# A change to a kernel

A Trainium2 kernel in Tile for eight cores. Each change is traced through the code before it is run; then its result is given, and at the end why.

## The reference

~~~python
import jax, jax.numpy as jnp
from jax import lax
import numpy as np
D_MODEL = 1024
BATCH = 1
SEQ = 256
DEPTH = 2
N_MIXERS = 2
N_HEADS = 16
HEAD_DIM = D_MODEL // N_HEADS
MOBA_BLOCK = 256
MOBA_TOPK = 3
Q_CHUNK = 128
POOL_WINDOWS = (2, 4, 8, 16)
N_POOL_GROUPS = len(POOL_WINDOWS)
POOL_GROUP_DIM = D_MODEL // N_POOL_GROUPS
D_FF = ((8 * D_MODEL // 3 + 127) // 128) * 128
N_ATTN_LAYERS = (DEPTH + N_MIXERS - 1) // N_MIXERS
N_POOL_LAYERS = DEPTH // N_MIXERS
EPS = 1e-6
NEG = -1e30
kernel_name = "hybrid_moba_pool_macaron"
def rmsnorm(x, g):
    xf = x.astype(jnp.float32)
    y = xf * lax.rsqrt(jnp.mean(xf * xf, axis=-1, keepdims=True) + EPS)
    return (y * g.astype(jnp.float32)).astype(x.dtype)
def swiglu(h, w_gate, w_up, w_down):
    return (jax.nn.silu(h @ w_gate) * (h @ w_up)) @ w_down
def alibi_slopes(n_heads):
    return jnp.exp2(-8.0 * jnp.arange(1, n_heads + 1, dtype=jnp.float32) / n_heads)
def moba_attention(h, w_qkv, w_o):
    B, S, D = h.shape
    H, dh, BS = N_HEADS, HEAD_DIM, MOBA_BLOCK
    qkv = h @ w_qkv
    q, k, v = jnp.split(qkv, 3, axis=-1)
    q = q.reshape(B, S, H, dh).astype(jnp.float32) * (dh ** -0.5)
    k = k.reshape(B, S, H, dh).astype(jnp.float32)
    v = v.reshape(B, S, H, dh).astype(jnp.float32)
    nb = -(-S // BS)
    pad = nb * BS - S
    k_pad = jnp.pad(k, ((0, 0), (0, pad), (0, 0), (0, 0)))
    v_pad = jnp.pad(v, ((0, 0), (0, pad), (0, 0), (0, 0)))
    k_blk = k_pad.reshape(B, nb, BS, H, dh).transpose(0, 3, 1, 2, 4)
    v_blk = v_pad.reshape(B, nb, BS, H, dh).transpose(0, 3, 1, 2, 4)
    k_mean = jnp.mean(k_blk, axis=3)
    slopes = alibi_slopes(H)
    n_sel = min(MOBA_TOPK, nb)
    b_ix = jnp.arange(B)[:, None, None, None]
    h_ix = jnp.arange(H)[None, None, :, None]
    def chunk(ci):
        t0 = ci * Q_CHUNK
        qc = lax.dynamic_slice_in_dim(q, t0, Q_CHUNK, axis=1)
        tpos = t0 + jnp.arange(Q_CHUNK, dtype=jnp.int32)
        j = t0 // BS
        gate = jnp.einsum('bchd,bhnd->bchn', qc, k_mean)
        gate = jnp.where(jnp.arange(nb) < j, gate, NEG)
        _, sel = lax.top_k(gate, n_sel)
        valid = jnp.arange(n_sel) < j
        kg = k_blk[b_ix, h_ix, sel]
        vg = v_blk[b_ix, h_ix, sel]
        kpos_sel = sel[..., None] * BS + jnp.arange(BS, dtype=jnp.int32)
        dist_sel = (tpos[None, :, None, None, None] - kpos_sel).astype(jnp.float32)
        s_sel = jnp.einsum('bchd,bchksd->bchks', qc, kg)
        s_sel = s_sel - slopes[None, None, :, None, None] * dist_sel
        s_sel = jnp.where(valid[None, None, None, :, None], s_sel, NEG)
        k_own = lax.dynamic_slice_in_dim(k_pad, j * BS, BS, axis=1)
        v_own = lax.dynamic_slice_in_dim(v_pad, j * BS, BS, axis=1)
        kpos_own = j * BS + jnp.arange(BS, dtype=jnp.int32)
        dist_own = tpos[:, None] - kpos_own[None, :]
        s_own = jnp.einsum('bchd,bshd->bchs', qc, k_own)
        s_own = s_own - slopes[None, None, :, None] * dist_own.astype(jnp.float32)[None, :, None, :]
        s_own = jnp.where((dist_own >= 0)[None, :, None, :], s_own, NEG)
        scores = jnp.concatenate([s_sel.reshape(B, Q_CHUNK, H, n_sel * BS), s_own], axis=-1)
        p = jax.nn.softmax(scores, axis=-1)
        p_sel = p[..., :n_sel * BS].reshape(B, Q_CHUNK, H, n_sel, BS)
        o = (jnp.einsum('bchks,bchksd->bchd', p_sel, vg)
             + jnp.einsum('bchs,bshd->bchd', p[..., n_sel * BS:], v_own))
        return o
    outs = lax.map(chunk, jnp.arange(S // Q_CHUNK, dtype=jnp.int32))
    o = outs.transpose(1, 0, 2, 3, 4).reshape(B, S, D).astype(h.dtype)
    return o @ w_o
def pool_mixer(h, w_pool, scale):
    B, S, D = h.shape
    G = POOL_GROUP_DIM
    hf = h.astype(jnp.float32)
    csum = jnp.concatenate([jnp.zeros((B, 1, D), jnp.float32), lax.cumsum(hf, axis=1)], axis=1)
    t = jnp.arange(S, dtype=jnp.int32)
    groups = []
    for g, w in enumerate(POOL_WINDOWS):
        c = csum[:, :, g * G:(g + 1) * G]
        lo = jnp.maximum(t + 1 - w, 0)
        win_sum = c[:, 1:] - c[:, lo]
        cnt = jnp.minimum(t + 1, w).astype(jnp.float32)
        groups.append(win_sum / cnt[None, :, None] - hf[:, :, g * G:(g + 1) * G])
    y = jnp.stack(groups, axis=2).astype(h.dtype)
    y = jnp.einsum('bsgc,gce->bsge', y, w_pool).reshape(B, S, D)
    return y * scale
def setup_float32(seed: int = 0) -> dict:
    key = jax.random.key(0)
    ks = jax.random.split(key, 11)
    f32 = jnp.float32
    x = jax.random.normal(ks[0], (BATCH, SEQ, D_MODEL), f32)
    ln_gains = 1.0 + 0.02 * jax.random.normal(ks[1], (DEPTH, 3, D_MODEL), f32)
    ffn_w_gate = jax.random.normal(ks[2], (DEPTH, 2, D_MODEL, D_FF), f32) * D_MODEL ** -0.5
    ffn_w_up = jax.random.normal(ks[3], (DEPTH, 2, D_MODEL, D_FF), f32) * D_MODEL ** -0.5
    ffn_w_down = jax.random.normal(ks[4], (DEPTH, 2, D_FF, D_MODEL), f32) * D_FF ** -0.5
    attn_w_qkv = jax.random.normal(ks[5], (N_ATTN_LAYERS, D_MODEL, 3 * D_MODEL), f32) * D_MODEL ** -0.5
    attn_w_o = jax.random.normal(ks[6], (N_ATTN_LAYERS, D_MODEL, D_MODEL), f32) * D_MODEL ** -0.5
    pool_w = jax.random.normal(ks[7], (N_POOL_LAYERS, N_POOL_GROUPS, POOL_GROUP_DIM, POOL_GROUP_DIM), f32) * POOL_GROUP_DIM ** -0.5
    pool_scale = 1.0 + 0.1 * jax.random.normal(ks[8], (N_POOL_LAYERS, D_MODEL), f32)
    final_gain = 1.0 + 0.02 * jax.random.normal(ks[9], (D_MODEL,), f32)
    return {"x": x, "ln_gains": ln_gains, "ffn_w_gate": ffn_w_gate, "ffn_w_up": ffn_w_up,
            "ffn_w_down": ffn_w_down, "attn_w_qkv": attn_w_qkv, "attn_w_o": attn_w_o,
            "pool_w": pool_w, "pool_scale": pool_scale, "final_gain": final_gain}
def reference_float32(x, ln_gains, ffn_w_gate, ffn_w_up, ffn_w_down, attn_w_qkv, attn_w_o, pool_w, pool_scale, final_gain):
    for i in range(DEPTH):
        h = rmsnorm(x, ln_gains[i, 0])
        x = x + 0.5 * swiglu(h, ffn_w_gate[i, 0], ffn_w_up[i, 0], ffn_w_down[i, 0])
        h = rmsnorm(x, ln_gains[i, 1])
        m = i // N_MIXERS
        if i % N_MIXERS == 0:
            x = x + moba_attention(h, attn_w_qkv[m], attn_w_o[m])
        else:
            x = x + pool_mixer(h, pool_w[m], pool_scale[m])
        h = rmsnorm(x, ln_gains[i, 2])
        x = x + 0.5 * swiglu(h, ffn_w_gate[i, 1], ffn_w_up[i, 1], ffn_w_down[i, 1])
    return rmsnorm(x, final_gain)
_drawn_inputs = setup_float32
def setup_float32(seed=0):
    import zlib
    import numpy as np
    out = dict(_drawn_inputs(seed))
    spreads = {}
    factors = {}
    for name, (base, spread) in spreads.items():
        noise = np.random.default_rng([zlib.crc32(name.encode()), seed]).standard_normal(out[name].shape)
        drawn = base * np.exp(spread * noise) if base else spread * noise
        out[name] = __import__('jax').numpy.asarray(drawn.astype(out[name].dtype))
    for name, factor in factors.items():
        out[name] = (out[name] * factor).astype(out[name].dtype)
    return out
def setup_inputs():
    return {k: jnp.asarray(v).astype(jnp.bfloat16) for k, v in setup_float32(0).items()}
def reference(**inputs):
    out = reference_float32(**{k: v.astype(jnp.float32) for k, v in inputs.items()})
    return jax.tree.map(lambda v: v.astype(jnp.bfloat16), out)
~~~

## The kernel

This version passes the check below.

~~~python
import numpy as np
from concourse import mybir
import concourse.bass as bass
AX = ("core_a", "core_b", "hbm")
D, S, DFF, F = 1024, 256, 2816, 352
EPS = 1e-6
BF = mybir.dt.bfloat16
FP = mybir.dt.float32
ACT = mybir.ActivationFunctionType
ALU = mybir.AluOpType
ENG = mybir.EngineType
def input_shard_spec():
    return {
        "x": (None, None, AX),
        "ln_gains": (None, None, AX),
        "ffn_w_gate": (None, None, None, AX),
        "ffn_w_up": (None, None, None, AX),
        "ffn_w_down": (None, None, AX, None),
        "attn_w_o": (None, None, AX),
        "pool_w": (None, ("core_a", "core_b"), None, "hbm"),
        "pool_scale": (None, AX),
        "final_gain": (AX,),
    }
def _alibi_table():
    q = np.arange(128)[:, None]
    k = np.arange(256)[None, :]
    dist = 128 + q - k
    t = np.zeros((8, 128, 2, 256), np.float32)
    for c in range(8):
        for i in range(2):
            slope = np.float32(2.0 ** (-8.0 * (2 * c + i + 1) / 16))
            t[c, :, i, :] = np.where(dist >= 0, -slope * dist.astype(np.float32), np.float32(-1e30))
    return t
def _pool_table(np_bf):
    t = np.arange(128)[:, None]
    tp = np.arange(128)[None, :]
    out = np.zeros((8, 128, 3, 128), np.float32)
    for c in range(8):
        w = (2, 4, 8, 16)[c // 2]
        d = tp - t
        inwin = (d >= 0) & (d < w)
        out[c, :, 0, :] = np.where(inwin, 1.0 / np.minimum(tp + 1, w), 0.0) - (d == 0)
        out[c, :, 1, :] = np.where(inwin, 1.0 / w, 0.0) - (d == 0)
        d2 = d + 128
        out[c, :, 2, :] = np.where((d2 >= 0) & (d2 < w), 1.0 / w, 0.0)
    return out.astype(np_bf)
def kernel(tc, ins, outs):
    nc = tc.nc
    np_bf = mybir.dt.np(BF) if hasattr(mybir.dt, "np") else None
    if np_bf is None:
        import ml_dtypes
        np_bf = ml_dtypes.bfloat16
    ident_np = np.eye(128, dtype=np.float32)
    t_alibi = nc.inline_tensor(_alibi_table(), name="alibi_tab")
    t_pool = nc.inline_tensor(_pool_table(np_bf), name="pool_tab")
    t_idb = nc.inline_tensor(np.concatenate([ident_np, 0.5 * ident_np], 1).astype(np_bf), name="ident_tab")
    t_idf = nc.inline_tensor(ident_np, name="identf_tab")
    out = outs[0]
    with tc.sbuf_pool(name="sb", bufs=1) as sb, tc.psum_pool(name="ps", bufs=1) as ps:
        cnt = [0]
        ROT = dict(snd=3, s=1, pr=2, dgs=2, ptb=2, o=2, sq=2, xg=4, res=4, resg=4, dg=2, rb=4, gs=2, sl=2, s2=2, a=2,
                   ms=4, rc=4, ot=2, sf=2, junk=2, ssrow=4)
        def T(shape, dt, nm):
            cnt[0] += 1
            if nm in ROT:
                return sb.tile(shape, dt, name=f"{nm}_{cnt[0]}", tag=nm, bufs=ROT[nm])
            return sb.tile(shape, dt, name=f"{nm}_{cnt[0]}")
        def P(shape, tag, dt=FP, bufs=1):
            cnt[0] += 1
            return ps.tile(shape, dt, name=f"p{tag}_{cnt[0]}", tag=tag, bufs=bufs)
        pid = nc.sync.partition_id()
        idb = T([128, 256], BF, "idb")
        idf = T([128, 128], FP, "idf")
        ident, halfid = idb[:, 0:128], idb[:, 128:256]
        onesf = T([128, 128], FP, "onesf")
        onesb = T([128, 1], BF, "onesb")
        mhalf = T([128, 1], FP, "mhalf")
        ones1 = T([1, 128], BF, "ones1")
        xin = [T([128, 128], BF, "xin") for _ in range(2)]
        grow = T([8, 128], BF, "grow")
        gfrow = T([1, 128], BF, "gfrow")
        gcol = T([128, 8], FP, "gcol")
        psg = T([128, 1], FP, "psg")
        gfb = T([128, 128], FP, "gfb")
        alibi = T([128, 2, 256], FP, "alibi")
        pmat = T([128, 3, 128], BF, "pmat")
        wg = [T([128, 8, 384], BF, f"wg{f}") for f in range(4)]
        wu = [T([128, 8, 384], BF, f"wu{f}") for f in range(4)]
        wd = [T([128, 3, 1024], BF, f"wd{f}") for f in range(4)]
        wqkv = T([128, 8, 3, 128], BF, "wqkv")
        wo = T([128, 8, 128], BF, "wo")
        wpool = T([128, 2, 128], BF, "wpool")
        RX = [[T([128, 8, 128], BF, f"rx{n}") for _ in range(2)] for n in range(6)]
        RS = [[T([8, 128], BF, f"rs{n}") for _ in range(2)] for n in range(6)]
        RA = [[T([128, 8, 128], BF, f"ra{n}") for _ in range(2)] for n in range(4)]
        RO = [T([128, 8, 128], BF, "ro") for _ in range(2)]
        RF = [T([128, 8, 65], FP, "rf") for _ in range(2)]
        recvs = [t[:] for g in RX + RS + RA for t in g] + [t[:] for t in RO + RF]
        dma = nc.sync.dma_start
        dma(out=xin[0][:], in_=ins["x"][0, 0:128, :])
        nc.scalar.dma_start(out=idb[:], in_=t_idb[:, :])
        dma(out=xin[1][:], in_=ins["x"][0, 128:256, :])
        nc.scalar.dma_start(out=grow[0:6, :], in_=ins["ln_gains"][:, :, :].rearrange("l i f -> (l i) f"))
        nc.scalar.dma_start(out=grow[6:7, :], in_=ins["pool_scale"][:, :])
        nc.scalar.dma_start(out=idf[:], in_=t_idf[:, :])
        def load_ffn(f):
            l, i = f // 2, f % 2
            g = ins["ffn_w_gate"][l, i].rearrange("(k p) f -> p k f", p=128)
            u = ins["ffn_w_up"][l, i].rearrange("(k p) f -> p k f", p=128)
            for q in range(4):
                dma(out=wg[f][:, 2 * q:2 * q + 2, 0:F], in_=g[:, 2 * q:2 * q + 2, :])
                if f == 0:
                    dma(out=wu[f][:, 2 * q:2 * q + 2, 0:F], in_=u[:, 2 * q:2 * q + 2, :])
            if f != 0:
                for q in range(4):
                    dma(out=wu[f][:, 2 * q:2 * q + 2, 0:F], in_=u[:, 2 * q:2 * q + 2, :])
            for kt in range(3):
                n = 128 if kt < 2 else 96
                dma(out=wd[f][0:n, kt, :], in_=ins["ffn_w_down"][l, i, kt * 128:kt * 128 + n, :])
        load_ffn(0)
        wq_src = ins["attn_w_qkv"][0].rearrange("(k p) f -> p k f", p=128)
        for j in range(3):
            for q in range(2):
                dma(out=wqkv[:, 4 * q:4 * q + 4, j, :], in_=wq_src[:, 4 * q:4 * q + 4, bass.ds(pid * 128 + j * 1024, 128)])
        dma(out=alibi[:], in_=t_alibi[bass.ds(pid, 1)].rearrange("o p a b -> (o p) a b"))
        dma(out=wo[:], in_=ins["attn_w_o"][0].rearrange("(k p) f -> p k f", p=128))
        load_ffn(1)
        load_ffn(2)
        dma(out=wpool[:], in_=ins["pool_w"][0, 0].rearrange("(k p) f -> p k f", p=128))
        dma(out=pmat[:], in_=t_pool[bass.ds(pid, 1)].rearrange("o p a b -> (o p) a b"))
        dma(out=gfrow[:], in_=ins["final_gain"][:].unsqueeze(0))
        load_ffn(3)
        nc.vector.memset(onesf[:], 1.0)
        nc.vector.memset(onesb[:], 1.0)
        nc.vector.memset(ones1[:], 1.0)
        nc.vector.memset(mhalf[:], -0.5)
        for f in range(4):
            nc.vector.memset(wg[f][:, :, F:384], 0.0)
            nc.vector.memset(wu[f][:, :, F:384], 0.0)
        pid_pe = nc.tensor.partition_id()
        grp2 = nc.tensor.snap((pid_pe // 2) * 2) if hasattr(nc.tensor, "snap") else (pid_pe // 2) * 2
        groups = [list(range(8))]
        with tc.collective(replica_groups=groups, shared_outs=recvs, sems=36) as cc, \
                tc.manual_schedule(engines={ENG.PE, ENG.Activation, ENG.DVE, ENG.Pool}):
            sem_i = [0]
            def bcast(dst, src, **kw):
                s = cc.sems[sem_i[0]]
                sem_i[0] += 1
                inc = cc.remote_dma_broadcast_einops(dst, src, remote_sem=s, **kw)
                cc.wait_inc(s, inc, acquire=[dst])
            res = [None, None]
            resg = [None, None]
            rcol = [None, None]
            rbc = [None, None]
            def publish(n, h):
                sq = T([128, 128], BF, "sq")
                nc.scalar.activation(out=sq[:], in_=res[h][:], func=ACT.Square)
                p = P([1, 128], "m", bufs=2)
                nc.tensor.matmul(p[:], lhsT=onesb[:], rhs=sq[:], start=True, stop=True)
                row = T([1, 128], BF, "ssrow")
                nc.vector.tensor_copy(out=row[:], in_=p[:])
                bcast(RS[n][h][:], row[:], repeat="R p f -> S (R p) f")
            def new_x(n, h, p, col, addg):
                xg = T([128, 128], BF, "xg")
                nc.vector.scalar_tensor_tensor(out=xg[:], in0=p, scalar=col, in1=addg, op0=ALU.mult, op1=ALU.add)
                bcast(RX[n][h][:], xg[:], repeat="R p f -> S p R f")
            def prep_resg(n, h):
                rg = T([128, 128], FP, "resg")
                nc.vector.tensor_scalar(out=rg[:], in0=res[h][:], scalar1=gcol[:, n:n + 1], scalar2=None, op0=ALU.mult)
                resg[h] = rg
            def start_x(h):
                p = P([128, 128], "s", dt=BF, bufs=2)
                nc.tensor.transpose(p[:], xin[h][:], ident)
                r = T([128, 128], FP, "res")
                xg = T([128, 128], BF, "xg")
                nc.vector.tensor_scalar(out=xg[:], in0=p[:], scalar1=gcol[:, 0:1], scalar2=None, op0=ALU.mult)
                bcast(RX[0][h][:], xg[:], repeat="R p f -> S p R f")
                nc.vector.tensor_copy(out=r[:], in_=p[:])
                res[h] = r
                publish(0, h)
            def rstd_a(n, h):
                p = P([128, 1], "m", bufs=2)
                nc.tensor.matmul(p[:], lhsT=RS[n][h][:], rhs=onesb[0:8, :], start=True, stop=True)
                v = T([128, 1], FP, "ms")
                nc.vector.tensor_scalar(out=v[:], in0=p[:], scalar1=1.0 / D, scalar2=EPS, op0=ALU.mult, op1=ALU.add)
                rc = T([128, 1], FP, "rc")
                nc.gpsimd.tensor_tensor(out=rc[:], in0=v[:], in1=mhalf[:], op=ALU.pow)
                rcol[h] = rc
            def rstd_b(n, h):
                dg = T([128, 128], FP, "dg")
                nc.vector.tensor_scalar(out=dg[:], in0=idf[:], scalar1=rcol[h][:], scalar2=None, op0=ALU.mult)
                p = P([128, 128], "m", bufs=2)
                nc.tensor.matmul(p[:], lhsT=onesf[:], rhs=dg[:], start=True, stop=True)
                rb = T([128, 128], FP, "rb")
                nc.scalar.activation(out=rb[:], in_=p[:], func=ACT.Copy)
                rbc[h] = rb
            def ffn_gu(f, n, h):
                x = RX[n][h]
                G = P([128, 3, 128], "g")
                U = P([128, 3, 128], "u")
                a = T([128, 3, 128], BF, "a")
                def mm(dst, w, m):
                    for k in range(8):
                        nc.tensor.matmul(dst[:, m, :], lhsT=w[:, k, m * 128:(m + 1) * 128], rhs=x[:, k, :], start=k == 0, stop=k == 7)
                mm(G, wg[f], 0)
                rstd_a(n, h)
                yield
                mm(G, wg[f], 1)
                yield
                rstd_b(n, h)
                mm(G, wg[f], 2)
                rb3 = rbc[h][:].unsqueeze(1).to_broadcast([128, 3, 128])
                gs = T([128, 3, 128], BF, "gs")
                nc.vector.tensor_tensor(out=gs[:], in0=G[:], in1=rb3, op=ALU.mult)
                sl = T([128, 3, 128], BF, "sl")
                nc.scalar.activation(out=sl[:], in_=gs[:], func=ACT.Silu)
                s2 = T([128, 3, 128], BF, "s2")
                nc.vector.tensor_tensor(out=s2[:], in0=sl[:], in1=rb3, op=ALU.mult)
                yield
                for m in range(3):
                    mm(U, wu[f], m)
                    nc.vector.tensor_tensor(out=a[:, m, :], in0=U[:, m, :], in1=s2[:, m, :], op=ALU.mult)
                    yield
                yield a
            def ffn_down(f, h, a):
                snd = T([128, 8, 128], BF, "snd")
                for half in range(2):
                    d = P([128, 4, 128], f"d{half}")
                    for jj in range(4):
                        j = half * 4 + jj
                        for kt in range(3):
                            n = 128 if kt < 2 else 96
                            nc.tensor.matmul(d[:, jj, :], lhsT=wd[f][0:n, kt, j * 128:(j + 1) * 128], rhs=a[0:n, kt, :], start=kt == 0, stop=kt == 2)
                    if half == 0:
                        nc.scalar.activation(out=snd[:, 0:4, :], in_=d[:], func=ACT.Copy)
                    else:
                        nc.vector.tensor_copy(out=snd[:, 4:6, :], in_=d[:, 0:2, :])
                        nc.scalar.activation(out=snd[:, 6:8, :], in_=d[:, 2:4, :], func=ACT.Copy)
                bcast(RA[f][h][:], snd[:], rearrange="R P S F -> S P R F")
            def ffn_sum(f, n, h):
                p = P([128, 128], "s", bufs=2)
                for r in range(8):
                    nc.tensor.matmul(p[:], lhsT=halfid, rhs=RA[f][h][:, r, :], start=r == 0, stop=r == 7)
                new_x(n, h, p[:], gcol[:, n:n + 1], resg[h][:])
                r2 = T([128, 128], FP, "res")
                nc.vector.tensor_tensor(out=r2[:], in0=p[:], in1=res[h][:], op=ALU.add)
                res[h] = r2
                publish(n, h)
            kT = T([128, 256], BF, "kT")
            vv = [T([128, 128], BF, "v") for _ in range(2)]
            qT = [T([128, 128], BF, "qT") for _ in range(2)]
            def attn_qkv(n, h):
                x = RX[n][h]
                pq = P([128, 3, 128], "g")
                for j in (0, 1):
                    for k in range(8):
                        nc.tensor.matmul(pq[:, j, :], lhsT=wqkv[:, k, j, :], rhs=x[:, k, :], start=k == 0, stop=k == 7)
                    if j == 0:
                        rstd_a(n, h)
                rstd_b(n, h)
                for k in range(8):
                    nc.tensor.matmul(pq[:, 2, :], lhsT=x[:, k, :], rhs=wqkv[:, k, 2, :], start=k == 0, stop=k == 7)
                nc.vector.tensor_tensor(out=qT[h][:], in0=pq[:, 0, :], in1=rbc[h][:], op=ALU.mult)
                nc.vector.tensor_tensor(out=kT[:, h * 128:(h + 1) * 128], in0=pq[:, 1, :], in1=rbc[h][:], op=ALU.mult)
                nc.scalar.activation(out=vv[h][:], in_=pq[:, 2, :], func=ACT.Copy, scale=rcol[h][:])
            def attn_core(h):
                nk = 128 * (h + 1)
                s = T([128, 2, 256], FP, "s")
                mx = T([128, 2], FP, "mx")
                nmx = T([128, 2], FP, "nmx")
                sm = T([128, 2], FP, "sm")
                rr = T([128, 2], FP, "rr")
                pr = T([128, 2, 256], BF, "pr")
                dgs = T([128, 2, 128], BF, "dgs")
                pss = []
                for i in range(2):
                    p = P([128, 256], "d%d" % i)
                    nc.tensor.matmul(p[:, 0:nk], lhsT=qT[h][64 * i:64 * i + 64, :], rhs=kT[64 * i:64 * i + 64, 0:nk], start=True, stop=True)
                    pss.append(p)
                for i in range(2):
                    nc.vector.scalar_tensor_tensor(out=s[:, i, 0:nk], in0=pss[i][:, 0:nk], scalar=0.125, in1=alibi[:, i, 256 - nk:256], op0=ALU.mult, op1=ALU.add)
                    nc.vector.tensor_reduce(out=mx[:, i:i + 1], in_=s[:, i, 0:nk], axis=mybir.AxisListType.X, op=ALU.max)
                    nc.vector.tensor_scalar(out=nmx[:, i:i + 1], in0=mx[:, i:i + 1], scalar1=-1.0, scalar2=None, op0=ALU.mult)
                    nc.scalar.activation(out=pr[:, i, 0:nk], in_=s[:, i, 0:nk], func=ACT.Exp, bias=nmx[:, i:i + 1], accum_out=sm[:, i:i + 1])
                for i in range(2):
                    nc.vector.reciprocal(out=rr[:, i:i + 1], in_=sm[:, i:i + 1])
                    nc.vector.tensor_scalar(out=dgs[:, i, :], in0=ident, scalar1=rr[:, i:i + 1], scalar2=None, op0=ALU.mult)
                pt = P([128, 4, 128], "u")
                ptb = T([128, 4, 128], BF, "ptb")
                po = P([128, 128], "s", bufs=2)
                for i in range(2):
                    for b in range(h + 1):
                        nc.tensor.matmul(pt[:, 2 * i + b, :], lhsT=pr[:, i, b * 128:(b + 1) * 128], rhs=dgs[:, i, :], start=True, stop=True)
                    nc.vector.tensor_copy(out=ptb[:, 2 * i:2 * i + h + 1, :], in_=pt[:, 2 * i:2 * i + h + 1, :])
                for i in range(2):
                    for b in range(h + 1):
                        nc.tensor.matmul(po[64 * i:64 * i + 64, :], lhsT=vv[b][:, 64 * i:64 * i + 64], rhs=ptb[:, 2 * i + b, :], start=b == 0, stop=b == h)
                ot = T([128, 128], BF, "ot")
                nc.vector.tensor_copy(out=ot[:], in_=po[:])
                bcast(RO[h][:], ot[:], repeat="R p f -> S p R f")
            def attn_out(n, h):
                p = P([128, 128], "s", bufs=2)
                for k in range(8):
                    nc.tensor.matmul(p[:], lhsT=wo[:, k, :], rhs=RO[h][:, k, :], start=k == 0, stop=k == 7)
                new_x(n, h, p[:], gcol[:, n:n + 1], resg[h][:])
                r2 = T([128, 128], FP, "res")
                nc.vector.tensor_tensor(out=r2[:], in0=p[:], in1=res[h][:], op=ALU.add)
                res[h] = r2
                publish(n, h)
            zz = [T([128, 128], BF, "z") for _ in range(2)]
            def pool_mix(n, h):
                x = RX[n][h]
                p = P([128, 128], "s", bufs=2)
                for k in range(2):
                    nc.tensor.matmul(p[:], lhsT=x[:, bass.ds(grp2 + k, 1), :].rearrange("p o f -> p (o f)"), rhs=wpool[:, k, :], start=k == 0, stop=k == 1)
                rstd_a(n, h)
                nc.scalar.activation(out=zz[h][:], in_=p[:], func=ACT.Copy, scale=rcol[h][:])
                p2 = P([128, 128], "s", bufs=2)
                nc.tensor.matmul(p2[:], lhsT=zz[h][:], rhs=pmat[:, h, :], start=True, stop=h == 0)
                if h:
                    nc.tensor.matmul(p2[:], lhsT=zz[0][:], rhs=pmat[:, 2, :], start=False, stop=True)
                new_x(n + 1, h, p2[:], psg[:], resg[h][:])
                r2 = T([128, 128], FP, "res")
                nc.vector.scalar_tensor_tensor(out=r2[:], in0=p2[:], scalar=gcol[:, 6:7], in1=res[h][:], op0=ALU.mult, op1=ALU.add)
                res[h] = r2
                publish(n + 1, h)
            def last_down(f, h, a):
                snd = T([128, 8, 128], BF, "snd")
                for half in range(2):
                    d = P([128, 4, 128], f"d{half}")
                    for kt in range(3):
                        n = 128 if kt < 2 else 96
                        nc.tensor.matmul(d[:].rearrange("p a b -> p (a b)"), lhsT=a[0:n, kt, :], rhs=wd[f][0:n, kt, half * 512:half * 512 + 512], start=kt == 0, stop=kt == 2)
                    nc.scalar.activation(out=snd[:, 4 * half:4 * half + 2, :], in_=d[:, 0:2, :], func=ACT.Copy)
                    nc.vector.tensor_copy(out=snd[:, 4 * half + 2:4 * half + 4, :], in_=d[:, 2:4, :])
                bcast(RA[f][h][:], snd[:], rearrange="R P S F -> S P R F")
            def last_sum(f, h):
                p = P([128, 128], "s", bufs=2)
                nc.tensor.matmul(p[:], lhsT=res[h][:], rhs=idf[:], start=True, stop=False)
                for r in range(8):
                    nc.tensor.matmul(p[:], lhsT=halfid, rhs=RA[f][h][:, r, :], start=False, stop=r == 7)
                sf = T([128, 65], FP, "sf")
                junk = T([128, 128], BF, "junk")
                nc.vector.tensor_tensor(out=sf[:, 0:64].bitcast(BF), in0=p[:], in1=gfb[:], op=ALU.mult)
                nc.scalar.activation(out=junk[:], in_=p[:], func=ACT.Square, accum_out=sf[:, 64:65])
                bcast(RF[h][:], sf[:], repeat="R p f -> S p R f")
            def last_norm(h):
                ms = T([128, 1], FP, "ms")
                v = T([128, 1], FP, "ms")
                rc = T([128, 1], FP, "rc")
                o = T([128, 1024], BF, "o")
                ss = RF[h][:, :, 64:65].rearrange("p r o -> p (r o)")
                xb = RF[h][:].rearrange("p r f -> p (r f)").bitcast(BF).rearrange("p (r f) -> p r f", r=8)
                nc.vector.tensor_reduce(out=ms[:], in_=ss, axis=mybir.AxisListType.X, op=ALU.add)
                nc.vector.tensor_scalar(out=v[:], in0=ms[:], scalar1=1.0 / D, scalar2=EPS, op0=ALU.mult, op1=ALU.add)
                nc.gpsimd.tensor_tensor(out=rc[:], in0=v[:], in1=mhalf[:], op=ALU.pow)
                ov = o[:].rearrange("p (r f) -> p r f", r=8)
                nc.vector.tensor_scalar(out=ov[:, 0:5], in0=xb[:, 0:5, 0:128], scalar1=rc[:], scalar2=None, op0=ALU.mult)
                nc.scalar.activation(out=ov[:, 5:8], in_=xb[:, 5:8, 0:128], func=ACT.Copy, scale=rc[:])
                dma(out=out[0, h * 128:(h + 1) * 128, :], in_=o[:])
            pt = P([128, 8], "m", dt=BF, bufs=2)
            nc.tensor.transpose(pt[:, 0:7], grow[0:7, :], ident[0:7, 0:7])
            nc.vector.tensor_copy(out=gcol[:, 0:7], in_=pt[:, 0:7])
            start_x(0)
            start_x(1)
            nc.vector.tensor_tensor(out=psg[:], in0=gcol[:, 6:7], in1=gcol[:, 5:6], op=ALU.mult)
            def run_ffn(f, n, prev_tail, last=False, b_pre=None):
                pass
            def drive(g, steps):
                r = None
                for _ in range(steps):
                    r = next(g)
                return r
            def ffn_pair(f, n, nn, mid_a=None, last=False):
                prep_resg(nn, 0) if not last else None
                g = ffn_gu(f, n, 0)
                drive(g, 5)
                if mid_a:
                    mid_a()
                drive(g, 1)
                a = drive(g, 1)
                (last_down if last else ffn_down)(f, 0, a)
                prep_resg(nn, 1) if not last else None
                g = ffn_gu(f, n, 1)
                drive(g, 5)
                if last:
                    last_sum(f, 0)
                else:
                    ffn_sum(f, nn, 0)
                drive(g, 1)
                a = drive(g, 1)
                (last_down if last else ffn_down)(f, 1, a)
            ffn_pair(0, 0, 1)
            prep_resg(2, 0)
            attn_qkv(1, 0)
            ffn_sum(0, 1, 1)
            prep_resg(2, 1)
            attn_core(0)
            attn_qkv(1, 1)
            attn_out(2, 0)
            attn_core(1)
            ffn_pair(1, 2, 3, mid_a=lambda: attn_out(2, 1))
            ffn_pair(2, 3, 4, mid_a=lambda: ffn_sum(1, 3, 1))
            prep_resg(5, 0)
            pool_mix(4, 0)
            ffn_sum(2, 4, 1)
            prep_resg(5, 1)
            pg = P([128, 128], "m", bufs=2)
            nc.tensor.matmul(pg[:], lhsT=ones1[:], rhs=gfrow[:], start=True, stop=True)
            nc.scalar.activation(out=gfb[:], in_=pg[:], func=ACT.Copy)
            ffn_pair(3, 5, None, mid_a=lambda: pool_mix(4, 1), last=True)
            last_norm(0)
            last_sum(3, 1)
            last_norm(1)
~~~

## The check

Each version is built for the chip and then run in the instruction-level simulator with its race detector on. The run must end, and the outputs must be finite and agree with the reference within bounds. A version can fail by a data race, a semaphore race, a deadlock, NaN or inf, wrong values, a read of memory that it has not written, or a refusal by the build. The simulator fills memory that was never written with NaN and refuses most reads of bytes that still belong to an earlier tile. Tile gives a tile its slot at its first write; tiles of one tag take their slots in the order in which the code first writes them, while other ready work may be reordered; a deadlock over slots is found when the kernel is built.

## Change 1, to the kernel above

~~~diff
--- before.py
+++ after.py
@@ -29,7 +29,7 @@
     for c in range(8):
         for i in range(2):
             slope = np.float32(2.0 ** (-8.0 * (2 * c + i + 1) / 16))
-            t[c, :, i, :] = np.where(dist >= 0, -slope * dist.astype(np.float32), np.float32(-1e30))
+            t[c, :, i, :] = np.where(dist >= 0, -8 * slope * dist.astype(np.float32), np.float32(-8e30))
     return t
 def _pool_table(np_bf):
     t = np.arange(128)[:, None]
@@ -77,10 +77,13 @@
         mhalf = T([128, 1], FP, "mhalf")
         ones1 = T([1, 128], BF, "ones1")
         xin = [T([128, 128], BF, "xin") for _ in range(2)]
-        grow = T([8, 128], BF, "grow")
+        grow = T([6, 128], BF, "grow")
+        prow = T([1, 128], BF, "prow")
+        warm = T([128, 1], FP, "warm")
         gfrow = T([1, 128], BF, "gfrow")
         gcol = T([128, 8], FP, "gcol")
         psg = T([128, 1], FP, "psg")
+        pscol = T([128, 1], FP, "pscol")
         gfb = T([128, 128], FP, "gfb")
         alibi = T([128, 2, 256], FP, "alibi")
         pmat = T([128, 3, 128], BF, "pmat")
@@ -96,13 +99,13 @@
         RO = [T([128, 8, 128], BF, "ro") for _ in range(2)]
         RF = [T([128, 8, 65], FP, "rf") for _ in range(2)]
         recvs = [t[:] for g in RX + RS + RA for t in g] + [t[:] for t in RO + RF]
+        nc.vector.memset(mhalf[:], -0.5)
         dma = nc.sync.dma_start
         dma(out=xin[0][:], in_=ins["x"][0, 0:128, :])
         nc.scalar.dma_start(out=idb[:], in_=t_idb[:, :])
+        dma(out=grow[:], in_=ins["ln_gains"][:, :, :].rearrange("l i f -> (l i) f"))
         dma(out=xin[1][:], in_=ins["x"][0, 128:256, :])
-        nc.scalar.dma_start(out=grow[0:6, :], in_=ins["ln_gains"][:, :, :].rearrange("l i f -> (l i) f"))
-        nc.scalar.dma_start(out=grow[6:7, :], in_=ins["pool_scale"][:, :])
-        nc.scalar.dma_start(out=idf[:], in_=t_idf[:, :])
+        nc.scalar.activation(out=warm[:], in_=mhalf[:], func=ACT.Silu)
         def load_ffn(f):
             l, i = f // 2, f % 2
             g = ins["ffn_w_gate"][l, i].rearrange("(k p) f -> p k f", p=128)
@@ -125,18 +128,19 @@
         dma(out=alibi[:], in_=t_alibi[bass.ds(pid, 1)].rearrange("o p a b -> (o p) a b"))
         dma(out=wo[:], in_=ins["attn_w_o"][0].rearrange("(k p) f -> p k f", p=128))
         load_ffn(1)
+        dma(out=prow[:], in_=ins["pool_scale"][:, :])
         load_ffn(2)
         dma(out=wpool[:], in_=ins["pool_w"][0, 0].rearrange("(k p) f -> p k f", p=128))
         dma(out=pmat[:], in_=t_pool[bass.ds(pid, 1)].rearrange("o p a b -> (o p) a b"))
         dma(out=gfrow[:], in_=ins["final_gain"][:].unsqueeze(0))
         load_ffn(3)
+        nc.vector.memset(onesb[:], 1.0)
         nc.vector.memset(onesf[:], 1.0)
-        nc.vector.memset(onesb[:], 1.0)
         nc.vector.memset(ones1[:], 1.0)
-        nc.vector.memset(mhalf[:], -0.5)
         for f in range(4):
-            nc.vector.memset(wg[f][:, :, F:384], 0.0)
-            nc.vector.memset(wu[f][:, :, F:384], 0.0)
+            (nc.vector if f == 0 else nc.gpsimd).memset(wg[f][:, :, F:384], 0.0)
+            (nc.vector if f == 0 else nc.gpsimd).memset(wu[f][:, :, F:384], 0.0)
+        nc.vector.tensor_copy(out=idf[:], in_=ident)
         pid_pe = nc.tensor.partition_id()
         grp2 = nc.tensor.snap((pid_pe // 2) * 2) if hasattr(nc.tensor, "snap") else (pid_pe // 2) * 2
         groups = [list(range(8))]
@@ -196,41 +200,51 @@
                 rbc[h] = rb
             def ffn_gu(f, n, h):
                 x = RX[n][h]
-                G = P([128, 3, 128], "g")
-                U = P([128, 3, 128], "u")
+                G = P([128, 2, 128], "g")
+                G2 = P([128, 4, 128], "d0")
+                U = P([128, 2, 128], "u")
+                U2 = P([128, 4, 128], "d1")
                 a = T([128, 3, 128], BF, "a")
+                gs = T([128, 3, 128], BF, "gs")
+                sl = T([128, 3, 128], BF, "sl")
+                s2 = T([128, 3, 128], BF, "s2")
                 def mm(dst, w, m):
                     for k in range(8):
-                        nc.tensor.matmul(dst[:, m, :], lhsT=w[:, k, m * 128:(m + 1) * 128], rhs=x[:, k, :], start=k == 0, stop=k == 7)
-                mm(G, wg[f], 0)
-                rstd_a(n, h)
-                yield
-                mm(G, wg[f], 1)
+                        nc.tensor.matmul(dst, lhsT=w[:, k, m * 128:(m + 1) * 128], rhs=x[:, k, :], start=k == 0, stop=k == 7)
+                def gate(src, lo, hi):
+                    rb = rbc[h][:].unsqueeze(1).to_broadcast([128, hi - lo, 128])
+                    nc.vector.tensor_tensor(out=gs[:, lo:hi, :], in0=src, in1=rb, op=ALU.mult)
+                    nc.scalar.activation(out=sl[:, lo:hi, :], in_=gs[:, lo:hi, :], func=ACT.Silu)
+                    nc.vector.tensor_tensor(out=s2[:, lo:hi, :], in0=sl[:, lo:hi, :], in1=rb, op=ALU.mult)
+                mm(G[:, 0, :], wg[f], 0)
                 yield
                 rstd_b(n, h)
-                mm(G, wg[f], 2)
-                rb3 = rbc[h][:].unsqueeze(1).to_broadcast([128, 3, 128])
-                gs = T([128, 3, 128], BF, "gs")
-                nc.vector.tensor_tensor(out=gs[:], in0=G[:], in1=rb3, op=ALU.mult)
-                sl = T([128, 3, 128], BF, "sl")
-                nc.scalar.activation(out=sl[:], in_=gs[:], func=ACT.Silu)
-                s2 = T([128, 3, 128], BF, "s2")
-                nc.vector.tensor_tensor(out=s2[:], in0=sl[:], in1=rb3, op=ALU.mult)
+                mm(G[:, 1, :], wg[f], 1)
                 yield
-                for m in range(3):
-                    mm(U, wu[f], m)
-                    nc.vector.tensor_tensor(out=a[:, m, :], in0=U[:, m, :], in1=s2[:, m, :], op=ALU.mult)
-                    yield
+                gate(G[:], 0, 2)
+                mm(G2[:, 0, :], wg[f], 2)
+                yield
+                gate(G2[:, 0:1, :], 2, 3)
+                mm(U[:, 0, :], wu[f], 0)
+                yield
+                mm(U[:, 1, :], wu[f], 1)
+                nc.vector.tensor_tensor(out=a[:, 0:2, :], in0=U[:], in1=s2[:, 0:2, :], op=ALU.mult)
+                yield
+                mm(U2[:, 0, :], wu[f], 2)
+                nc.vector.tensor_tensor(out=a[:, 2, :], in0=U2[:, 0, :], in1=s2[:, 2, :], op=ALU.mult)
                 yield a
-            def ffn_down(f, h, a):
+            def ffn_down(f, h, a, between=None):
                 snd = T([128, 8, 128], BF, "snd")
                 for half in range(2):
                     d = P([128, 4, 128], f"d{half}")
-                    for jj in range(4):
-                        j = half * 4 + jj
-                        for kt in range(3):
-                            n = 128 if kt < 2 else 96
-                            nc.tensor.matmul(d[:, jj, :], lhsT=wd[f][0:n, kt, j * 128:(j + 1) * 128], rhs=a[0:n, kt, :], start=kt == 0, stop=kt == 2)
+                    for kts in ((0, 1), (2,)):
+                        for jj in range(4):
+                            j = half * 4 + jj
+                            for kt in kts:
+                                n = 128 if kt < 2 else 96
+                                nc.tensor.matmul(d[:, jj, :], lhsT=wd[f][0:n, kt, j * 128:(j + 1) * 128], rhs=a[0:n, kt, :], start=kt == 0 and jj == 0, stop=kt == 2, skip_group_check=True)
+                        if half == 1 and kts == (0, 1) and between:
+                            between()
                     if half == 0:
                         nc.scalar.activation(out=snd[:, 0:4, :], in_=d[:], func=ACT.Copy)
                     else:
@@ -256,8 +270,7 @@
                     for k in range(8):
                         nc.tensor.matmul(pq[:, j, :], lhsT=wqkv[:, k, j, :], rhs=x[:, k, :], start=k == 0, stop=k == 7)
                     if j == 0:
-                        rstd_a(n, h)
-                rstd_b(n, h)
+                        rstd_b(n, h)
                 for k in range(8):
                     nc.tensor.matmul(pq[:, 2, :], lhsT=x[:, k, :], rhs=wqkv[:, k, 2, :], start=k == 0, stop=k == 7)
                 nc.vector.tensor_tensor(out=qT[h][:], in0=pq[:, 0, :], in1=rbc[h][:], op=ALU.mult)
@@ -266,7 +279,6 @@
             def attn_core(h):
                 nk = 128 * (h + 1)
                 s = T([128, 2, 256], FP, "s")
-                mx = T([128, 2], FP, "mx")
                 nmx = T([128, 2], FP, "nmx")
                 sm = T([128, 2], FP, "sm")
                 rr = T([128, 2], FP, "rr")
@@ -278,10 +290,8 @@
                     nc.tensor.matmul(p[:, 0:nk], lhsT=qT[h][64 * i:64 * i + 64, :], rhs=kT[64 * i:64 * i + 64, 0:nk], start=True, stop=True)
                     pss.append(p)
                 for i in range(2):
-                    nc.vector.scalar_tensor_tensor(out=s[:, i, 0:nk], in0=pss[i][:, 0:nk], scalar=0.125, in1=alibi[:, i, 256 - nk:256], op0=ALU.mult, op1=ALU.add)
-                    nc.vector.tensor_reduce(out=mx[:, i:i + 1], in_=s[:, i, 0:nk], axis=mybir.AxisListType.X, op=ALU.max)
-                    nc.vector.tensor_scalar(out=nmx[:, i:i + 1], in0=mx[:, i:i + 1], scalar1=-1.0, scalar2=None, op0=ALU.mult)
-                    nc.scalar.activation(out=pr[:, i, 0:nk], in_=s[:, i, 0:nk], func=ACT.Exp, bias=nmx[:, i:i + 1], accum_out=sm[:, i:i + 1])
+                    nc.vector.tensor_tensor_reduce(out=s[:, i, 0:nk], in0=pss[i][:, 0:nk], in1=alibi[:, i, 256 - nk:256], scale=-0.125, scalar=3.0e38, op0=ALU.add, op1=ALU.min, accum_out=nmx[:, i:i + 1])
+                    nc.scalar.activation(out=pr[:, i, 0:nk], in_=s[:, i, 0:nk], func=ACT.Exp, bias=nmx[:, i:i + 1], scale=-1.0, accum_out=sm[:, i:i + 1])
                 for i in range(2):
                     nc.vector.reciprocal(out=rr[:, i:i + 1], in_=sm[:, i:i + 1])
                     nc.vector.tensor_scalar(out=dgs[:, i, :], in0=ident, scalar1=rr[:, i:i + 1], scalar2=None, op0=ALU.mult)
@@ -313,7 +323,6 @@
                 p = P([128, 128], "s", bufs=2)
                 for k in range(2):
                     nc.tensor.matmul(p[:], lhsT=x[:, bass.ds(grp2 + k, 1), :].rearrange("p o f -> p (o f)"), rhs=wpool[:, k, :], start=k == 0, stop=k == 1)
-                rstd_a(n, h)
                 nc.scalar.activation(out=zz[h][:], in_=p[:], func=ACT.Copy, scale=rcol[h][:])
                 p2 = P([128, 128], "s", bufs=2)
                 nc.tensor.matmul(p2[:], lhsT=zz[h][:], rhs=pmat[:, h, :], start=True, stop=h == 0)
@@ -321,7 +330,7 @@
                     nc.tensor.matmul(p2[:], lhsT=zz[0][:], rhs=pmat[:, 2, :], start=False, stop=True)
                 new_x(n + 1, h, p2[:], psg[:], resg[h][:])
                 r2 = T([128, 128], FP, "res")
-                nc.vector.scalar_tensor_tensor(out=r2[:], in0=p2[:], scalar=gcol[:, 6:7], in1=res[h][:], op0=ALU.mult, op1=ALU.add)
+                nc.vector.scalar_tensor_tensor(out=r2[:], in0=p2[:], scalar=pscol[:], in1=res[h][:], op0=ALU.mult, op1=ALU.add)
                 res[h] = r2
                 publish(n + 1, h)
             def last_down(f, h, a):
@@ -359,56 +368,66 @@
                 nc.scalar.activation(out=ov[:, 5:8], in_=xb[:, 5:8, 0:128], func=ACT.Copy, scale=rc[:])
                 dma(out=out[0, h * 128:(h + 1) * 128, :], in_=o[:])
             pt = P([128, 8], "m", dt=BF, bufs=2)
-            nc.tensor.transpose(pt[:, 0:7], grow[0:7, :], ident[0:7, 0:7])
-            nc.vector.tensor_copy(out=gcol[:, 0:7], in_=pt[:, 0:7])
+            nc.tensor.transpose(pt[:, 0:6], grow[:], ident[0:6, 0:6])
+            nc.vector.tensor_copy(out=gcol[:, 0:6], in_=pt[:, 0:6])
             start_x(0)
             start_x(1)
-            nc.vector.tensor_tensor(out=psg[:], in0=gcol[:, 6:7], in1=gcol[:, 5:6], op=ALU.mult)
-            def run_ffn(f, n, prev_tail, last=False, b_pre=None):
-                pass
+            rstd_a(0, 0)
             def drive(g, steps):
                 r = None
                 for _ in range(steps):
                     r = next(g)
                 return r
-            def ffn_pair(f, n, nn, mid_a=None, last=False):
-                prep_resg(nn, 0) if not last else None
-                g = ffn_gu(f, n, 0)
-                drive(g, 5)
-                if mid_a:
-                    mid_a()
-                drive(g, 1)
-                a = drive(g, 1)
-                (last_down if last else ffn_down)(f, 0, a)
-                prep_resg(nn, 1) if not last else None
-                g = ffn_gu(f, n, 1)
-                drive(g, 5)
-                if last:
-                    last_sum(f, 0)
-                else:
-                    ffn_sum(f, nn, 0)
-                drive(g, 1)
-                a = drive(g, 1)
-                (last_down if last else ffn_down)(f, 1, a)
-            ffn_pair(0, 0, 1)
+            def gu(f, n, h, at=None):
+                g = ffn_gu(f, n, h)
+                for i in range(6):
+                    a = next(g)
+                    if at and i in at:
+                        at[i]()
+                return a
+            prep_resg(1, 0)
+            prep_resg(1, 1)
+            a = gu(0, 0, 0)
+            ffn_down(0, 0, a, between=lambda: rstd_a(0, 1))
+            a = gu(0, 0, 1, {3: lambda: ffn_sum(0, 1, 0)})
+            ffn_down(0, 1, a, between=lambda: rstd_a(1, 0))
             prep_resg(2, 0)
+            nc.scalar.activation(out=warm[:], in_=mhalf[:], func=ACT.Exp)
             attn_qkv(1, 0)
+            attn_core(0)
             ffn_sum(0, 1, 1)
             prep_resg(2, 1)
-            attn_core(0)
+            rstd_a(1, 1)
             attn_qkv(1, 1)
             attn_out(2, 0)
             attn_core(1)
-            ffn_pair(1, 2, 3, mid_a=lambda: attn_out(2, 1))
-            ffn_pair(2, 3, 4, mid_a=lambda: ffn_sum(1, 3, 1))
-            prep_resg(5, 0)
+            nc.scalar.activation(out=warm[:], in_=mhalf[:], func=ACT.Silu)
+            rstd_a(2, 0)
+            prep_resg(3, 0)
+            a = gu(1, 2, 0, {3: lambda: (attn_out(2, 1), prep_resg(3, 1))})
+            ffn_down(1, 0, a, between=lambda: rstd_a(2, 1))
+            a = gu(1, 2, 1, {3: lambda: (ffn_sum(1, 3, 0), prep_resg(4, 0))})
+            ffn_down(1, 1, a, between=lambda: rstd_a(3, 0))
+            a = gu(2, 3, 0, {3: lambda: (ffn_sum(1, 3, 1), prep_resg(4, 1))})
+            ffn_down(2, 0, a, between=lambda: rstd_a(3, 1))
+            pt = P([128, 2], "m", dt=BF, bufs=2)
+            nc.tensor.transpose(pt[:, 0:1], prow[:], ident[0:1, 0:1])
+            nc.vector.tensor_copy(out=pscol[:], in_=pt[:, 0:1])
+            nc.vector.tensor_tensor(out=psg[:], in0=pscol[:], in1=gcol[:, 5:6], op=ALU.mult)
+            pg = P([128, 128], "m", bufs=2)
+            nc.tensor.matmul(pg[:], lhsT=ones1[:], rhs=gfrow[:], start=True, stop=True)
+            nc.scalar.activation(out=gfb[:], in_=pg[:], func=ACT.Copy)
+            a = gu(2, 3, 1, {3: lambda: (ffn_sum(2, 4, 0), prep_resg(5, 0))})
+            ffn_down(2, 1, a, between=lambda: rstd_a(4, 0))
             pool_mix(4, 0)
             ffn_sum(2, 4, 1)
             prep_resg(5, 1)
-            pg = P([128, 128], "m", bufs=2)
-            nc.tensor.matmul(pg[:], lhsT=ones1[:], rhs=gfrow[:], start=True, stop=True)
-            nc.scalar.activation(out=gfb[:], in_=pg[:], func=ACT.Copy)
-            ffn_pair(3, 5, None, mid_a=lambda: pool_mix(4, 1), last=True)
+            rstd_a(5, 0)
+            a = gu(3, 5, 0, {2: lambda: rstd_a(4, 1), 3: lambda: pool_mix(4, 1)})
+            last_down(3, 0, a)
+            rstd_a(5, 1)
+            a = gu(3, 5, 1, {3: lambda: last_sum(3, 0)})
+            last_down(3, 1, a)
             last_norm(0)
             last_sum(3, 1)
             last_norm(1)
~~~

### Trace

1. The diff, in order:
- The alibi table is multiplied by 8, with mask -8e30.
- `grow` shrinks to [6,128]; `prow`, `warm` and `pscol` are new.
- The `mhalf` memset moves up. `grow` loads on sync. `idf` becomes a cast of `ident`. A Silu goes into `warm`.
- Pad memsets for f≥1 move to `nc.gpsimd`.
- `ffn_gu` uses tags g, d0, u, d1 and six yields, without `rstd_a`.
- `ffn_down` reorders its matmuls, sets one start per bank, and gains a `between` hook.
- `attn_qkv` and `pool_mix` lose `rstd_a`.
- `attn_core` gets `tensor_tensor_reduce` with a negated score.
- `pool_mix` reads `pscol`.
- The driver is unrolled with explicit hooks, and `attn_core(0)` moves before `ffn_sum(0,1,1)`.

2. Alibi and softmax. The new instruction has `op0=add`, `scale=-0.125`, `op1=min`, start 3.0e38. With the table at 8·alibi, s = -0.125·(qk + 8·alibi) = -(0.125·qk + alibi), the old score negated. Its minimum is minus the old maximum, so `nmx` carries the same number as before. The Exp takes `scale=-1.0` and bias `nmx`, giving exp(score - max). A masked entry is s = +1e30, and exp(-1e30 + nmx) = 0. Each query keeps its own key, so the minimum is finite; 3.0e38 and 8e30 both fit fp32. One input is PSUM and the other SBUF, within the limit of one PSUM tensor input. The arguments are taken as (in0 op0 in1)·scale with a reduction started at `scalar`; that meaning matches every constant chosen. The Trainium skill does not say more about this instruction.

3. Small tiles. `ln_gains` is locally (2,3,128), so `grow` has 6 rows, all loaded. The transpose writes `pt[:, 0:6]` and the copy fills `gcol[:, 0:6]`. Does anything still read column 6? `pool_mix` now takes `pscol`, `psg` is built from `pscol`, and `prep_resg` goes to 5 at most. No reader is left.

4. `prow` transpose writes one bf16 column of `pt` [128,2]. The Trainium skill's PSUM page says an odd count zeroes the half-word after it; that is column 1 of the same tile, unread. `pscol` and `psg` are written before `pool_mix(4, 0)`.

5. `mhalf` is memset before the warm Silu; `warm` is never read. `idf` is cast from `ident` after its DMA, a tracked dependency, and 0 and 1 are exact. `onesb` is set before `publish`. Pool memsets touch columns 352..383 of SBUF weights while DMA fills 0..351: disjoint bytes, legal memory for Pool.

6. PSUM banks: g, u, d0, d1, two m, two s make 8. In tag g, G takes 1024 bytes and pq 1536; in tag u, U takes 1024 and pt 2048; G2 and U2 take 2048 each. All fit one bank.

7. `ffn_gu`, yields counted: after G0 (0), G1 (1), gate(0,2) and G2 (2), gate(2,3) and U0 (3), U1 and a[0:2] (4), a[2] (5). `gu` makes six `next` calls, and the sixth returns `a`. At i=3 U0 is complete and the hook uses only m and s banks. Then U1's start clears bits in the u bank; does U0 suffer? Only bits are cleared, and U0 receives no more matmuls, so its data stands.

8. Does a slot cycle arise? In `gu(0,0,0)` G2 takes d0, is read by gate(2,3), then `ffn_down` takes d0. U2 takes d1, is read for `a[:, 2, :]`, then half 1 takes d1. Each releasing read lies earlier in program order than the write that needs the slot. The same holds for m: every P in `rstd_a`, `rstd_b` and `publish` is read straight after its matmul. No backward edge.

9. `ffn_down` accumulation. Half 0: jj=0 kt=0 has start, clearing bits across the bank on all four quadrants (output is 128 partitions). jj=0 kt=1 adds. jj=1 kt=0 has no start: bits of columns 128..255 are clear, so it overwrites; kt=1 adds. jj=2 and 3 likewise. Then kt=2 (96 rows) adds for all four. Half 1 is the same in d1; `rstd_a` in between writes an m bank, so its start leaves d1's bits alone. This is the idiom the PSUM page gives. The stale bits and data of G2 or U2 are covered by the start at jj=0. `skip_group_check=True` marks the deliberate form.

10. kt 0 and 1 read a[:,0:2], written before; kt=2 reads `a[0:96, 2]`, written before too. Rows 96..127 are zeros through the padded weights and unused.

11. `rcol` before each use. rstd_a(0,0) precedes gu(0,0,0), whose `rstd_b` runs at the second step. Then (0,1) before gu(0,0,1); (1,0) in ffn_down(0,1), after the publish in ffn_sum(0,1,0); `attn_qkv(1,0)` uses it. (1,1) comes after ffn_sum(0,1,1), before attn_qkv(1,1). (2,0) after attn_out(2,0); (2,1) in ffn_down(1,0), after attn_out(2,1). (3,0), (3,1) and (4,0) follow their publishes. (5,0) follows pool_mix(4,0). (4,1) at i=2 precedes pool_mix(4,1) at i=3; (5,1) comes after it. No h=1 value is replaced early.

12. `resg`: (1,0) and (1,1) come from the initial residuals. (2,0) is made after ffn_sum(0,1,0), (2,1) after ffn_sum(0,1,1), (3,0) after attn_out(2,0), (3,1) after attn_out(2,1), (4,h) after ffn_sum(1,3,h), (5,h) after ffn_sum(2,4,h). Each has the residual and gain its consumer needs.

13. Moving `attn_core(0)` earlier: it reads `qT[0]`, `kT[:, 0:128]` and `vv[0]`, all made by attn_qkv(1,0). d0 and d1 are free after ffn_down(0,1)'s evacuation. `rr`, `nmx` and `sm` stay per call.

14. Collectives: RX 12, RS 12, RA 8, RO 2, RF 2 give 36 semaphores, equal to `sems=36`. All cores run one order, and each wait's broadcast is issued earlier in that order, so no cross-core cycle appears. Each receive buffer is still used once.

15. Bank sharing between engines: gate reads g while PE writes d0; a[0:2] reads u while PE writes d1. Any same-bank pair has a tracked dependency.

16. Weighing: no fault is found. The riskiest accesses are the start-less matmuls into `d[:, 1..3, :]`, closed by `start=kt == 0 and jj == 0` being first in the bank, and the argument meaning of `tensor_tensor_reduce`, where only an unforeseen builder or simulator rule could bite. The forecast is a pass.

Verdict before the run: it passes the check (chance of passing: 83 in 100).

### Result

The version passed the check.

## Why change 1 passed

A near version gave wrong values:

~~~text
AssertionError: relative error 3.606269e-01 > 2e-2
assert 0.36062694896412845 < 0.02
~~~

From that version to this one:

~~~diff
--- before.py
+++ after.py
@@ -243,5 +243,5 @@
                             for kt in kts:
                                 n = 128 if kt < 2 else 96
-                                nc.tensor.matmul(d[:, jj, :], lhsT=wd[f][0:n, kt, j * 128:(j + 1) * 128], rhs=a[0:n, kt, :], start=kt == 0, stop=kt == 2, skip_group_check=True)
+                                nc.tensor.matmul(d[:, jj, :], lhsT=wd[f][0:n, kt, j * 128:(j + 1) * 128], rhs=a[0:n, kt, :], start=kt == 0 and jj == 0, stop=kt == 2, skip_group_check=True)
                         if half == 1 and kts == (0, 1) and between:
                             between()
~~~

The place most likely to break is `ffn_down`. The change splits the loop into `for kts in ((0, 1), (2,))`, so all four `jj` column groups of one bank `d` ([128, 4, 128] fp32, 2048 bytes) are partly summed before any gets its `kt=2` term.

The rule is on the Trainium skill's PSUM page: a matmul with the first flag clears the written-bits of the whole bank over the quadrants it writes, leaving the data. A later matmul without the flag overwrites where the bit is clear and adds where it is set.

With `start=kt == 0 and jj == 0` only the first matmul into the bank clears. For `jj` 1 to 3 the `kt=0` matmul finds clear bits and overwrites, and `kt` 1 and 2 add.

The near version had `start=kt == 0`. Each new `jj` cleared the bits of the columns before it. At `kt=2` the columns of `jj` 0, 1 and 2 were overwritten by the last product, losing `kt` 0 and 1; only `jj=3` kept its sum. The message, a relative error of 3.606269e-01 against 2e-2, fits finite sums with terms missing. `skip_group_check=True` stands in both versions.

The kernel before the change also wrote `start=kt == 0`, but finished all three `kt` of one `jj` before the next started, so no open sum was cleared.

The trace in hindsight. The forecast was right. Step 9 decided it: it ran the bank's matmuls in order and showed that one start lets `jj` 1 to 3 overwrite first and then add. Step 7 used the same fact for U0, whose sum is complete before U1 starts. Step 2 rested on a guess about the arguments of `tensor_tensor_reduce`, "taken as (in0 op0 in1)·scale"; the pass supports that reading in the simulator, and the chip was not run. The doubt over a builder rule there and over `skip_group_check` is settled for the build and simulator only.

To carry over. When a loop change leaves several accumulation groups open in one PSUM bank and quadrant, check that only the first matmul into that bank and quadrant carries `start` (or, on trn2, that VectorE has memset the region to 0 first and no matmul carries it), and that the groups use disjoint columns.
